# A change to a kernel

A Trainium2 kernel in Tile for eight cores. Each change is traced through the code before it is run; then its result is given, and at the end why.

## The inputs

From the reference program:

~~~python
D_MODEL = 1024
BATCH = 1
SEQ = 256
DEPTH = 2
POOL_WINDOWS = (2, 4, 8, 16)
N_POOL_GROUPS = 4
POOL_GROUP_DIM = 64
POOL_WIDTH = N_POOL_GROUPS * POOL_GROUP_DIM
DIFF_HEADS = 6
DIFF_HEAD_DIM = 64
DIFF_V_DIM = 2 * DIFF_HEAD_DIM
DIFF_QK = 2 * DIFF_HEADS * DIFF_HEAD_DIM
DIFF_WIDTH = DIFF_HEADS * DIFF_V_DIM
DIFF_QBLOCK = 128
CONV_CH = 256
CONV_WIDTH = 31
MOBA_HEADS = 6
MOBA_HEAD_DIM = 128
MOBA_WIDTH = MOBA_HEADS * MOBA_HEAD_DIM
MOBA_BLOCK = 256
MOBA_TOPK = 3
MOBA_QCHUNK = 16
MIX_WIDTH = POOL_WIDTH + DIFF_WIDTH
AB_IN = POOL_WIDTH + 2 * DIFF_QK + DIFF_WIDTH
CD_IN = 2 * CONV_CH + 3 * MOBA_WIDTH
D_FF = -(-8 * D_MODEL // (3 * 256)) * 256
N_AB = (DEPTH + 1) // 2
N_CD = DEPTH // 2
EPS = 1e-6
NEG = -1e30
kernel_name = "hybrid_pool_diffattn_conformer_moba_trunk"
_drawn_inputs = setup_float32
def setup_float32(seed: int = 0) -> dict:
    key = jax.random.key(0)
    ks = jax.random.split(key, 20)
    f32 = jnp.float32
    def nrm(k, shape, s):
        return jax.random.normal(k, shape, f32) * s
    return {
        "x": nrm(ks[0], (BATCH, SEQ, D_MODEL), 1.0),
        "norm_mix_g": 1.0 + nrm(ks[1], (DEPTH, D_MODEL), 0.02),
        "norm_ffn_g": 1.0 + nrm(ks[2], (DEPTH, D_MODEL), 0.02),
        "norm_final_g": 1.0 + nrm(ks[3], (D_MODEL,), 0.02),
        "ab_w_in": nrm(ks[4], (N_AB, D_MODEL, AB_IN), D_MODEL ** -0.5),
        "ab_w_out": nrm(ks[5], (N_AB, MIX_WIDTH, D_MODEL), MIX_WIDTH ** -0.5),
        "pool_w": nrm(ks[6], (N_AB, N_POOL_GROUPS, POOL_GROUP_DIM, POOL_GROUP_DIM), POOL_GROUP_DIM ** -0.5),
        "pool_scale": 1.0 + nrm(ks[7], (N_AB, POOL_WIDTH), 0.02),
        "diff_lambda": nrm(ks[8], (N_AB, 4, DIFF_HEAD_DIM), 0.1),
        "diff_subln_g": 1.0 + nrm(ks[9], (N_AB, DIFF_V_DIM), 0.02),
        "cd_w_in": nrm(ks[10], (N_CD, D_MODEL, CD_IN), D_MODEL ** -0.5),
        "cd_w_out": nrm(ks[11], (N_CD, MIX_WIDTH, D_MODEL), MIX_WIDTH ** -0.5),
        "conv_w": nrm(ks[12], (N_CD, CONV_WIDTH, CONV_CH), CONV_WIDTH ** -0.5),
        "conv_b": nrm(ks[13], (N_CD, CONV_CH), 0.02),
        "conv_ln_g": 1.0 + nrm(ks[14], (N_CD, CONV_CH), 0.02),
        "conv_ln_b": nrm(ks[15], (N_CD, CONV_CH), 0.02),
        "ffn_w_gate": nrm(ks[16], (DEPTH, D_MODEL, D_FF), D_MODEL ** -0.5),
        "ffn_w_up": nrm(ks[17], (DEPTH, D_MODEL, D_FF), D_MODEL ** -0.5),
        "ffn_w_down": nrm(ks[18], (DEPTH, D_FF, D_MODEL), D_FF ** -0.5),
    }
def setup_float32(seed=0):
    import zlib
    import numpy as np
    out = dict(_drawn_inputs(seed))
    spreads = {}
    factors = {'norm_ffn_g': 3.253,
     'norm_final_g': 3.013,
     'pool_scale': 7.182,
     'diff_subln_g': 3.933,
     'conv_b': 5.781,
     'conv_ln_g': 8.0,
     'conv_ln_b': 8.0}
    for name, (base, spread) in spreads.items():
        noise = np.random.default_rng([zlib.crc32(name.encode()), seed]).standard_normal(out[name].shape)
        drawn = base * np.exp(spread * noise) if base else spread * noise
        out[name] = __import__('jax').numpy.asarray(drawn.astype(out[name].dtype))
    for name, factor in factors.items():
        out[name] = (out[name] * factor).astype(out[name].dtype)
    return out
def setup_inputs():
    return {k: jnp.asarray(v).astype(jnp.bfloat16) for k, v in setup_float32(0).items()}
~~~

## The kernel

This version passes the check below.

~~~python
import heapq
import numpy as np
import ml_dtypes
import concourse.bass as bass
from concourse import mybir
AF = mybir.ActivationFunctionType
ALU = mybir.AluOpType
AX = mybir.AxisListType
BF = mybir.dt.bfloat16
F32 = mybir.dt.float32
ALL = ("core_a", "core_b", "hbm")
EPS = 1e-6
WINDOWS = (2, 4, 8, 16)
def input_shard_spec():
    return {
        "ab_w_out": (None, None, ALL),
        "cd_w_out": (None, None, ALL),
        "ffn_w_gate": (None, None, ALL),
        "ffn_w_up": (None, None, ALL),
        "ffn_w_down": (None, ALL, None),
    }
def _bf(a):
    return np.ascontiguousarray(a.astype(ml_dtypes.bfloat16))
def _consts():
    i = np.arange(128)
    ident = np.eye(128, dtype=np.float32)
    mask = np.where(i[None, :] <= i[:, None], 0.0, -1e30).astype(np.float32)
    c1 = _bf(np.concatenate([ident, mask], axis=1))
    bands = []
    s, t = i[:, None], i[None, :]
    for w in WINDOWS:
        inside = ((t - s) >= 0) & ((t - s) < w)
        first = np.where(inside, 1.0 / np.minimum(t + 1, w), 0.0) - ident
        own = np.where(inside, 1.0 / w, 0.0) - ident
        prev = np.where((t + 128 - s) < w, 1.0 / w, 0.0)
        bands += [first, own, prev]
    cband = _bf(np.concatenate(bands, axis=1))
    wide = np.zeros((128, 15 * 128), np.float32)
    wide[:, 7 * 128:8 * 128] = ident
    sel = np.zeros((128, 8, 128), np.float32)
    for p in range(128):
        for c in range(8):
            sel[p, c, (p % 16) * 8 + c] = 1.0
    same = (i[:, None] // 8 == i[None, :] // 8).astype(np.float32)
    spread = (np.arange(8)[:, None] == (i[None, :] % 8)).astype(np.float32)
    return dict(c1=c1, cband=cband, wide=_bf(wide), sel=_bf(sel.reshape(128, 1024)),
                same=np.ascontiguousarray(same), spread=_bf(spread))
LAM = 8.0
START = (1.0, 2.2)
WIN0, WIN0P = (9.0, 10.2), (7.0, 8.2)
DIAG = 12.0
AT = {"y0": (20.0, 22.0), "h0": (23.0, 25.0), "r0": (32.0, 35.0), "n0": (35.0, 38.0),
      "y1": (43.0, 46.0), "h1": (45.5, 49.0), "r1": (55.0, 58.0)}
def kernel(tc, ins, outs):
    nc = tc.nc
    groups = [list(range(8))]
    pid = nc.partition_id()
    cst = {k: nc.inline_tensor(v, name="cst_" + k) for k, v in _consts().items()}
    x = ins["x"][0]
    out = outs[0][0]
    from contextlib import ExitStack
    with ExitStack() as es:
        pool = es.enter_context(tc.sbuf_pool(name="sbuf", bufs=1))
        pa = es.enter_context(tc.psum_pool(name="pacc", bufs=2))
        p1 = es.enter_context(tc.psum_pool(name="pone", bufs=1))
        names = ["y0", "h0", "r0", "n0", "y1", "h1", "o"]
        land = {(n, X): pool.tile([128, 8, 128], BF, name=f"l_{n}_{X}") for n in names for X in (0, 1)}
        for X in (0, 1):
            land["r1", X] = pool.tile([128, 1024], BF, name=f"l_r1_{X}")
            for n in ("h0", "n0", "h1"):
                land[n + "s", X] = pool.tile([128, 8, 1], F32, name=f"l_{n}s_{X}")
        land["first", 0] = pool.tile([128, 8, 1], F32, name="l_first")
        xt = [pool.tile([128, 1024], BF, name=f"x{X}") for X in (0, 1)]
        c1 = pool.tile([128, 256], BF, name="c1")
        vr = pool.tile([8, 128], BF, name="vr")
        nc.sync.dma_start(out=xt[0][:], in_=x[0:128, :])
        nc.scalar.dma_start(out=vr[:], in_=ins["norm_mix_g"][0].rearrange("(k p) -> k p", p=128))
        nc.scalar.dma_start(out=c1[:], in_=cst["c1"][:, :])
        nc.sync.dma_start(out=xt[1][:], in_=x[128:256, :])
        keys = list(land)
        with tc.collective(replica_groups=groups, shared_outs=[land[k][:] for k in keys], sems=len(keys)) as cc:
            sem = dict(zip(keys, cc.sems))
            order = {mybir.EngineType.PE, mybir.EngineType.Activation, mybir.EngineType.DVE, mybir.EngineType.Pool,
                     mybir.EngineType.SP}
            def prog(role):
                with tc.manual_schedule(engines=order):
                    _role(nc, cc, sem, land, pool, pa, p1, ins, cst, xt, c1, vr, x, out, pid, role)
            with tc.If(pid >= 2) as a0:
                prog(2)
            with a0.Else():
                with tc.If(pid == 0) as a1:
                    prog(0)
                with a1.Else():
                    prog(1)
def _run(streams):
    heap = [(t, i, g) for i, (t, g) in enumerate(streams)]
    heapq.heapify(heap)
    while heap:
        t, i, g = heapq.heappop(heap)
        try:
            d = next(g)
        except StopIteration:
            continue
        t = max(t, d[0]) if isinstance(d, tuple) else t + d
        heapq.heappush(heap, (t, i, g))
def _role(nc, cc, sem, land, pool, pa, p1, ins, cst, xt, c1, vr, x, out, pid, role):
    attn = role == 2
    mm = nc.tensor.matmul
    T = nc.tensor.transpose
    act = nc.scalar.activation
    V = nc.vector
    G = nc.gpsimd
    nc.scalar.preload_act_table_set("exp_and_others")
    def sb(shape, dtype, name):
        return pool.tile(shape, dtype, name=name)
    def acc(X):
        return pa.tile([128, 512], F32, name=f"acc{X}")
    def tr(X):
        return p1.tile([128, 1024], BF, name=f"tr{X}")
    def st(X):
        return p1.tile([128, 512], F32, name=f"st{X}")
    def st16(X):
        return p1.tile([128, 1024], BF, name=f"st{X}")
    ident, mask = c1[:, 0:128], c1[:, 128:256]
    def own(src):
        return src[:, bass.ds(pid * 128, 128)] if attn else src[:, role * 128:(role + 1) * 128]
    def ld(dst, src):
        nc.sync.dma_start(out=dst, in_=src)
    def rows(src, k0, k1):
        return src[k0 * 128:k1 * 128, :].rearrange("(k p) f -> p k f", p=128)
    w0, w1 = ins["ab_w_in"][0], ins["cd_w_in"][0]
    NW0 = 384 if attn else 128
    NW1 = 384 if attn else 512
    win = [sb([128, 8, NW0], BF, "win0"), sb([128, 8, NW1], BF, "win1")]
    def load_win(l, k0, k1):
        w = (w0, w1)[l]
        if not attn:
            ld(win[l][:, k0:k1, :], rows(w[:, role * 128:(role + 1) * 128] if l == 0 else w[:, 0:512], k0, k1))
            return
        base = (256, 512)[l]
        for j in range(3):
            ld(win[l][:, k0:k1, j * 128:(j + 1) * 128], rows(w[:, bass.ds(pid * 128 + (base + j * 768 - 256), 128)], k0, k1))
    wo = [sb([128, 8, 128], BF, f"wo{l}") for l in (0, 1)]
    wg = [sb([128, 8, 352], BF, f"wg{l}") for l in (0, 1)]
    wu = [sb([128, 8, 352], BF, f"wu{l}") for l in (0, 1)]
    wd = [sb([128, 3, 1024], BF, f"wd{l}") for l in (0, 1)]
    def load_wo(l):
        for k in (0, 4):
            ld(wo[l][:, k:k + 4, :], rows(ins[("ab_w_out", "cd_w_out")[l]][0], k, k + 4))
    def load_gu(t, name, l, k0, k1, step):
        for k in range(k0, k1, step):
            ld(t[l][:, k:k + step, :], rows(ins[name][l], k, k + step))
    def load_wd(l):
        d = ins["ffn_w_down"][l]
        ld(wd[l][:, 0, :], d[0:128, :])
        ld(wd[l][:, 1, :], d[128:256, :])
        ld(wd[l][0:96, 2, :], d[256:352, :])
    NV = 4 if attn else 74
    load_win(0, 0, 4)
    load_win(0, 4, 8)
    vr2 = sb([NV, 128], BF, "vr2")
    if attn:
        lam_r = sb([128, 256], BF, "lam_r")
        ld(lam_r[:], ins["diff_lambda"][0].flatten().partition_broadcast(128))
    else:
        bands = sb([128, 2, 3, 128], BF, "bands")
        ld(bands[:], cst["cband"][:, role * 768:(role + 1) * 768].rearrange("p (g k t) -> p g k t", g=2, k=3))
        pw = sb([128, 128], BF, "pw")
        G.memset(pw[:], 0.0)
        for g in (0, 1):
            ld(pw[g * 64:(g + 1) * 64, g * 64:(g + 1) * 64], ins["pool_w"][0, 2 * role + g])
        for r0, n in ((4, "pool_scale"), (6, "conv_b"), (8, "conv_ln_g"), (10, "conv_ln_b")):
            ld(vr2[r0:r0 + 2, :], ins[n][:, :].rearrange("a (k p) -> (a k) p", p=128))
        ld(vr2[12:74, :], ins["conv_w"][0].rearrange("a (k p) -> (a k) p", p=128))
    ld(vr2[0:1, :], own(ins["norm_ffn_g"][0:1, :]))
    ld(vr2[1:2, :], own(ins["norm_mix_g"][1:2, :]))
    ld(vr2[2:3, :], own(ins["norm_ffn_g"][1:2, :]))
    ld(vr2[3:4, :], ins["diff_subln_g"][:, :])
    xc = sb([128, 2, 128], BF, "xc")
    ld(xc[:], (x[:, bass.ds(pid * 128, 128)] if attn else x[:, role * 128:(role + 1) * 128]).rearrange("(k p) f -> p k f", p=128))
    load_wo(0)
    load_gu(wg, "ffn_w_gate", 0, 0, 8, 4)
    load_gu(wu, "ffn_w_up", 0, 0, 8, 4)
    load_wd(0)
    er = sb([128, 1024], BF, "er")
    sel = sb([128, 8, 128], BF, "sel")
    same = sb([128, 128], F32, "same")
    spread = sb([8, 128], BF, "spread")
    g8 = sb([8, 128], BF, "g8")
    gates = []
    def gate(t):
        g = sb([1, 8], t.dtype, f"gate{len(gates)}")
        gates.append(g)
        ld(g[:], t[0:1, 0:8])
    def loads_a():
        load_win(1, 0, 4)
        load_win(1, 4, 8)
        load_wo(1)
        load_gu(wg, "ffn_w_gate", 1, 0, 4, 2)
    def loads_b():
        load_gu(wg, "ffn_w_gate", 1, 4, 8, 2)
        load_gu(wu, "ffn_w_up", 1, 0, 8, 2)
        ld(spread[:], cst["spread"][:, :])
        ld(g8[:], ins["norm_final_g"][:].rearrange("(c f) -> c f", f=128))
    def loads_c():
        wide = cst["wide"]
        ld(er[:], wide[:, bass.ds(896 - pid * 128, 1024)] if attn else wide[:, 896 - role * 128:1920 - role * 128])
        load_wd(1)
        ld(same[:], cst["same"][:, :])
        ld(sel[:], cst["sel"][:, :].rearrange("p (c m) -> p c m", c=8))
    ones = sb([128, 128], BF, "ones")
    V.memset(ones[:], 1.0)
    mhalf = sb([128, 1], F32, "mhalf")
    V.memset(mhalf[:], -0.5)
    identf = sb([128, 128], F32, "identf")
    vec = sb([128, 8], F32, "vec")
    vec2 = sb([128, NV], F32, "vec2")
    gf = sb([128, 128], F32, "gf")
    h = [sb([128, 128], F32, f"h{X}") for X in (0, 1)]
    if attn:
        qz = [sb([128, 2, 128], BF, f"qz{X}") for X in (0, 1)]
        for X in (0, 1):
            V.memset(qz[X][:], 0.0)
        gsub = sb([128, 1], F32, "gsub")
        nlam = sb([128, 1], F32, "nlam")
    else:
        diag = sb([128, 62, 128], BF, "diag")
        wh = sb([128, 62], BF, "wh")
        centre = sb([128, 2, 128], BF, "centre")
        onesf = sb([128, 128], F32, "onesf")
        Rall = sb([128, 256], F32, "Rall")
        lnh = sb([128, 4], F32, "lnh")
        V.memset(onesf[:], 1.0)
        V.memset(centre[:, 1, :], -1.0 / 256)
    def send(key, src, **pat):
        inc = cc.remote_dma_broadcast_einops(land[key][:], src, remote_sem=sem[key], **pat)
        cc.wait_inc(sem[key], inc, acquire=[land[key][:]])
    def gather(n, X, src):
        send((n, X), src, repeat="R p f -> S p R f")
    gather("first", 0, mhalf[:, 0:1])
    def powh(m, tag):
        r = sb([128, 1], F32, tag)
        G.tensor_tensor(r[:], m, mhalf[:], op=ALU.pow)
        return r
    def setup():
        vp = tr(0)
        T(vp[:, 0:8], vr[:], ident[0:8, 0:8])
        V.tensor_copy(vec[:], vp[:, 0:8])
        V.tensor_copy(identf[:], ident)
        if attn:
            yield (LAM,)
            lp = sb([128, 2, 64], F32, "lp")
            lr = lam_r[:].rearrange("p (a b c) -> p a b c", a=2, b=2)
            V.tensor_tensor(lp[:], lr[:, :, 0, :], lr[:, :, 1, :], op=ALU.mult)
            ls = sb([128, 2], F32, "ls")
            V.tensor_reduce(ls[:], lp[:], axis=AX.X, op=ALU.add)
            le = sb([128, 2], F32, "le")
            act(le[:], ls[:], AF.Exp)
            V.scalar_tensor_tensor(nlam[:], le[:, 1:2], -0.2, le[:, 0:1], op0=ALU.add, op1=ALU.subtract)
    def setup2(X):
        vp = st16(X)
        T(vp[:, 0:NV], vr2[:], ident[0:NV, 0:NV])
        V.tensor_copy(vec2[:], vp[:, 0:NV])
        yield 0.3
        for i in (0, 1):
            xcp = tr(X)
            T(xcp[:, 0:128], xc[:, i, :], ident)
            act(h[i][:], xcp[:, 0:128], AF.Copy)
        if attn:
            V.tensor_scalar(gsub[:], vec2[:, 3:4], 0.8, None, op0=ALU.mult)
            return
        V.tensor_scalar(wh[:], vec2[:, 12:74], 0.5, None, op0=ALU.mult)
        V.tensor_scalar(centre[:, 0, :], ident, -1.0 / 256, None, op0=ALU.add)
        V.tensor_scalar(lnh[:], vec2[:, 8:12], 0.5, None, op0=ALU.mult)
    def diags():
        for j in range(0, 62, 6):
            n = min(6, 62 - j)
            V.tensor_tensor(diag[:, j:j + n, :], ident.unsqueeze(1).to_broadcast([128, n, 128]),
                            wh[:, j:j + n].unsqueeze(2).to_broadcast([128, n, 128]), op=ALU.mult)
            yield 0.9
    def gains():
        gp = acc(1)
        mm(gp[:, 0:128], spread[:], g8[:], start=True, stop=True)
        act(gf[:], gp[:, 0:128], AF.Copy)
        yield 0.1
    kT, vS, qTs = [None, None], [None, None], [None, None]
    xT, uS = [None, None], [None, None]
    hb = {}
    def publish(n, X, p, col, last=False):
        hg = sb([128, 128], BF, f"hg_{n}{X}")
        V.tensor_scalar(hg[:], p, vec2[:, col:col + 1], None, op0=ALU.mult)
        gather(n, X, hg[:])
        yield 0.3
        sq = sb([128, 128], BF, f"sq_{n}{X}")
        act(sq[:], p, AF.Square)
        yield 0.3
        ss = acc(X)
        mm(ss[:, 0:1], sq[:], ones[:, 0:1], start=True, stop=True)
        yield 0.1
        s1 = sb([128, 1], F32, f"ss_{n}{X}")
        V.tensor_copy(s1[:], ss[:, 0:1])
        gather(n + "s", X, s1[:])
        yield 0.1
        if last:
            hb[X] = sb([128, 128], BF, f"hb{X}")
            act(hb[X][:], p, AF.Copy)
        else:
            V.tensor_copy(h[X][:], p)
    def half_rstd(n, X):
        j = sb([128, 8], F32, f"rj_{n}{X}")
        m = sb([128, 1], F32, f"rm_{n}{X}")
        V.tensor_scalar(j[:], land[n + "s", X][:].rearrange("p r b -> p (r b)"), 4.0 / 1024, 4.0 * EPS,
                        op0=ALU.mult, op1=ALU.add, accum_out=m[:])
        return powh(m[:], f"rr_{n}{X}")
    def l0_pre(X):
        sq = sb([128, 1024], BF, f"xsq{X}")
        ss = sb([128, 1], F32, f"xss{X}")
        act(sq[:], xt[X][:], AF.Square, accum_out=ss[:])
        yield 0.8
        ta, tb = tr(X), st16(X)
        for k in range(8):
            T((ta, tb)[k // 4][:, (k % 4) * 128:(k % 4 + 1) * 128], xt[X][:, k * 128:(k + 1) * 128], ident)
        m = sb([128, 1], F32, f"xm{X}")
        V.tensor_scalar(m[:], ss[:], 1.0 / 1024, EPS, op0=ALU.mult, op1=ALU.add)
        r = powh(m[:], f"xr{X}")
        yield 0.5
        o = xT[X] = sb([128, 8, 128], BF, f"xT{X}")
        V.tensor_tensor(o[:, 0:4, :], ta[:, 0:512].rearrange("p (k t) -> p k t", k=4),
                        vec[:, 0:4].unsqueeze(2).to_broadcast([128, 4, 128]), op=ALU.mult)
        for k in range(4, 8):
            act(o[:, k, :], tb[:, (k - 4) * 128:(k - 3) * 128], AF.Copy, scale=vec[:, k:k + 1])
        return r
    def qkv(X, src, l, rstd, qscale, kscale):
        w = win[l]
        p, pv = acc(X), acc(X)
        for k in range(8):
            mm(p[:, 0:256], src[:, k, :], w[:, k, 0:256], start=(k == 0), stop=(k == 7))
        yield 0.85
        for k in range(8):
            mm(pv[:, 0:128], src[:, k, :], w[:, k, 256:384], start=(k == 0), stop=(k == 7))
        r = rstd()
        qk = sb([128, 256], BF, f"qk{l}{X}")
        V.tensor_scalar(qk[:], p[:, 0:256], r[:], kscale, op0=ALU.mult, op1=ALU.mult)
        yield 0.45
        v = vS[X] = sb([128, 128], BF, f"v{l}{X}")
        if kscale == 1.0:
            act(v[:], pv[:, 0:128], AF.Copy, scale=r[:])
        else:
            V.tensor_scalar(v[:], pv[:, 0:128], r[:], kscale, op0=ALU.mult, op1=ALU.mult)
        tq, tk = tr(X), st16(X)
        T(tq[:, 0:128], qk[:, 0:128], ident)
        T(tk[:, 0:128], qk[:, 128:256], ident)
        yield 0.2
        kT[X] = sb([128, 128], BF, f"kT{l}{X}")
        V.tensor_copy(kT[X][:], tk[:, 0:128])
        if l == 1:
            qT = sb([128, 128], BF, f"qT{l}{X}")
            act(qT[:], tq[:, 0:128], AF.Copy, scale=qscale)
            qTs[X] = [qT[:]]
        else:
            for u in (0, 1):
                rs = slice(u * 64, (u + 1) * 64)
                act(qz[X][rs, u, :], tq[rs, 0:128], AF.Copy, scale=qscale)
            qTs[X] = [qz[X][:, u, :] for u in (0, 1)]
        yield 0.4
    def probs(X, subs, res):
        nk = 128 * (X + 1)
        ss = [acc(X) for _ in range(subs)]
        for u in range(subs):
            for kt in range(X + 1):
                o = ss[u][:, kt * 128:(kt + 1) * 128]
                if kt == X:
                    mm(o, ident, mask, start=True, stop=False)
                mm(o, qTs[X][u], kT[kt][:], start=(kt != X), stop=True)
        yield 0.25
        nm = sb([128, subs], F32, f"nm{subs}{X}")
        for u in reversed(range(subs)):
            V.tensor_reduce(nm[:, u:u + 1], ss[u][:, 0:nk], axis=AX.X, op=ALU.max, negate=True)
        yield 0.3
        for u in reversed(range(subs)):
            P = sb([128, nk], BF, f"P{subs}{u}{X}")
            sm = sb([128, 1], F32, f"sm{subs}{u}{X}")
            act(P[:], ss[u][:, 0:nk], AF.Exp, bias=nm[:, u:u + 1], accum_out=sm[:])
            res[:0] = [(P, sm)]
            yield 0.45
    def transposed(a, X, tag):
        n = X + 1
        t = tr(X)
        for j in range(n):
            T(t[:, j * 128:(j + 1) * 128], a[:, j * 128:(j + 1) * 128], ident)
        yield 0.2
        o = sb([128, n, 128], BF, tag)
        V.tensor_copy(o[:].rearrange("p a b -> p (a b)"), t[:, 0:n * 128])
        yield 0.25
        return o
    def l0_attn(X):
        r = yield from l0_pre(X)
        yield (WIN0[X],)
        yield from qkv(X, xT[X], 0, lambda: r, 0.125, 1.0)
        if X == 1:
            yield from setup2(X)
        res = []
        yield from probs(X, 2, res)
        (P0, s0), (P1, s1) = res
        nk = 128 * (X + 1)
        ri = sb([128, 1], F32, f"ri{X}")
        V.reciprocal(ri[:], s1[:])
        c = sb([128, 1], F32, f"cc{X}")
        V.scalar_tensor_tensor(c[:], ri[:], nlam[:], s0[:], op0=ALU.mult, op1=ALU.mult)
        a = sb([128, nk], BF, f"a{X}")
        V.scalar_tensor_tensor(a[:], P1[:], c[:], P0[:], op0=ALU.mult, op1=ALU.add)
        e0 = sb([128, 1], F32, f"e0{X}")
        V.scalar_tensor_tensor(e0[:], s0[:], EPS, s0[:], op0=ALU.mult, op1=ALU.mult)
        yield 0.7
        aT = yield from transposed(a, X, f"aT0{X}")
        o = st(X)
        for kt in range(X + 1):
            mm(o[:, 0:128], aT[:, kt, :], vS[kt][:], start=(kt == 0), stop=(kt == X))
        yield 0.2
        sq = sb([128, 128], BF, f"osq{X}")
        ss = sb([128, 1], F32, f"oss{X}")
        act(sq[:], o[:, 0:128], AF.Square, accum_out=ss[:])
        yield 0.35
        m = sb([128, 1], F32, f"om{X}")
        V.tensor_scalar(m[:], ss[:], 1.0 / 128, e0[:], op0=ALU.mult, op1=ALU.add)
        rr = powh(m[:], f"orr{X}")
        yield 0.8
        y = sb([128, 128], BF, f"y{X}")
        V.tensor_scalar(y[:], o[:, 0:128], rr[:], None, op0=ALU.mult)
        yield 0.3
        t = tr(X)
        T(t[:, 0:128], y[:], ident)
        yield 0.2
        yT = sb([128, 128], BF, f"yT0{X}")
        V.tensor_scalar(yT[:], t[:, 0:128], gsub[:], None, op0=ALU.mult)
        gather("y0", X, yT[:])
    def l0_pool(X):
        r = yield from l0_pre(X)
        yield (WIN0P[X],)
        p = acc(X)
        for k in range(8):
            mm(p[:, 0:128], xT[X][:, k, :], win[0][:, k, :], start=(k == 0), stop=(k == 7))
        yield 0.6
        u = uS[X] = sb([128, 128], BF, f"u{X}")
        V.tensor_scalar(u[:], p[:, 0:128], r[:], None, op0=ALU.mult)
        yield 0.4
        if X == 0:
            yield from setup2(X)
        dT = st(X)
        for g in (0, 1):
            cols = slice(g * 64, (g + 1) * 64)
            if X == 0:
                mm(dT[cols, 0:128], uS[0][:, cols], bands[:, g, 0, :], start=True, stop=True)
            else:
                mm(dT[cols, 0:128], uS[0][:, cols], bands[:, g, 2, :], start=True, stop=False)
                mm(dT[cols, 0:128], uS[1][:, cols], bands[:, g, 1, :], start=False, stop=True)
        yield 0.3
        d = sb([128, 128], BF, f"dT{X}")
        V.tensor_copy(d[:], dT[:, 0:128])
        yield 0.3
        yp = acc(X)
        mm(yp[:, 0:128], pw[:], d[:], start=True, stop=True)
        yield 0.2
        yT = sb([128, 128], BF, f"yT0{X}")
        V.tensor_scalar(yT[:], yp[:, 0:128], vec2[:, 4 + role:5 + role], None, op0=ALU.mult)
        gather("y0", X, yT[:])
    def out_proj(X, l):
        p = st(X)
        mm(p[:, 0:128], identf[:], h[X][:], start=True, stop=False)
        yield (AT[f"y{l}"][X],)
        Y = land[f"y{l}", X]
        for k in range(8):
            if l == 1 and k < 2:
                rhs = Y[:, 0:2, k * 64:(k + 1) * 64]
                o = p[:, 0:128].rearrange("p (a b) -> p a b", a=2)
            else:
                rhs, o = Y[:, k, :], p[:, 0:128]
            mm(o, wo[l][:, k, :], rhs, start=False, stop=(k == 7))
        yield 0.6
        yield from publish(f"h{l}", X, p[:, 0:128], 0 if l == 0 else 2, last=(l == 1))
    def ffn(X, l):
        yield (AT[f"h{l}"][X],)
        n = f"h{l}"
        H = land[n, X]
        g, u = acc(X), acc(X)
        for k in range(8):
            mm(g[:, 0:352], H[:, k, :], wg[l][:, k, :], start=(k == 0), stop=(k == 7))
        for k in range(8):
            mm(u[:, 0:352], H[:, k, :], wu[l][:, k, :], start=(k == 0), stop=(k == 7))
        yield 0.2
        rh = half_rstd(n, X)
        r2 = sb([128, 1], F32, f"r2{l}{X}")
        V.scalar_tensor_tensor(r2[:], rh[:], 2.0, rh[:], op0=ALU.mult, op1=ALU.mult)
        yield 1.0
        th = sb([128, 352], BF, f"th{l}{X}")
        act(th[:], g[:, 0:352], AF.Tanh, scale=rh[:])
        yield 0.6
        w = sb([128, 352], BF, f"fw{l}{X}")
        V.scalar_tensor_tensor(w[:], th[:], 1.0, g[:, 0:352], op0=ALU.add, op1=ALU.mult)
        yield 0.6
        a = sb([128, 352], BF, f"fa{l}{X}")
        V.scalar_tensor_tensor(a[:], w[:], r2[:], u[:, 0:352], op0=ALU.mult, op1=ALU.mult)
        yield 0.6
        t, t2 = tr(X), st16(X)
        for j in (0, 1):
            T(t[:, j * 128:(j + 1) * 128], a[:, j * 128:(j + 1) * 128], ident)
        T(t2[0:96, 0:128], a[:, 256:352], ident)
        yield 0.3
        aT = sb([128, 3, 128], BF, f"faT{l}{X}")
        V.tensor_copy(aT[:, 0:2, :].rearrange("p a b -> p (a b)"), t[:, 0:256])
        act(aT[0:96, 2, :], t2[0:96, 0:128], AF.Copy)
        yield 0.4
        kk = [128, 128, 96]
        part = sb([128, 8, 128], BF, f"part{l}{X}")
        pf = part[:].rearrange("p a b -> p (a b)")
        ps = [acc(X), acc(X)]
        for half in (0, 1):
            p = ps[half]
            c = slice(half * 512, half * 512 + 512)
            if l == 0:
                for dt in range(4):
                    cd = (half * 4 + dt) * 128
                    for j in range(3):
                        mm(p[:, dt * 128:(dt + 1) * 128], wd[l][0:kk[j], j, cd:cd + 128], aT[0:kk[j], j, :],
                           start=(j == 0), stop=(j == 2))
            else:
                mm(p[:], hb[X][:], er[:, c], start=True, stop=False)
                for j in range(3):
                    mm(p[:], aT[0:kk[j], j, :], wd[l][0:kk[j], j, c], start=False, stop=(j == 2))
        yield 0.8
        act(pf[:, 0:512], ps[0][:], AF.Copy)
        yield 0.6
        V.tensor_copy(pf[:, 512:1024], ps[1][:])
        if l == 0:
            send(("r0", X), part[:], rearrange="R p S f -> S p R f")
        else:
            send(("r1", X), pf, rearrange="R (S t) f -> S (R t) f")
    def reduce0(X):
        p = st(X)
        mm(p[:, 0:128], identf[:], h[X][:], start=True, stop=False)
        yield (AT["r0"][X],)
        R = land["r0", X]
        for k in range(8):
            mm(p[:, 0:128], ident, R[:, k, :], start=False, stop=(k == 7))
        yield 0.6
        yield from publish("n0", X, p[:, 0:128], 1)
    def l1_attn(X):
        yield (AT["n0"][X],)
        yield from qkv(X, land["n0", X], 1, lambda: half_rstd("n0", X), 128 ** -0.5, 2.0)
        res = []
        yield from probs(X, 1, res)
        ((P, sm),) = res
        ri = sb([128, 1], F32, f"ri1{X}")
        V.reciprocal(ri[:], sm[:])
        a = sb([128, 128 * (X + 1)], BF, f"a1{X}")
        V.tensor_scalar(a[:], P[:], ri[:], None, op0=ALU.mult)
        yield 0.4
        aT = yield from transposed(a, X, f"aT1{X}")
        o = st(X)
        for kt in range(X + 1):
            mm(o[:, 0:128], vS[kt][:], aT[:, kt, :], start=(kt == 0), stop=(kt == X))
        yield 0.2
        yT = sb([128, 128], BF, f"yT1{X}")
        V.tensor_copy(yT[:], o[:, 0:128])
        gather("y1", X, yT[:])
    def l1_conv(X):
        yield (AT["n0"][X],)
        t0 = X * 128 + role * 64
        lo = max(t0 - 30, 0)
        n, pad = t0 + 64 - lo, 30 - (t0 - lo)
        segs = []
        pos = lo
        while pos < t0 + 64:
            hx = pos // 128
            end = min((hx + 1) * 128, t0 + 64)
            segs.append((hx, pos - hx * 128, end - pos, pos - lo))
            pos = end
        pr = [acc(X), acc(X)]
        w = win[1]
        for c in (2, 3, 0, 1):
            for hx, s, m, o in segs:
                H = land["n0", hx]
                for k in range(8):
                    mm(pr[c // 2][:, (c % 2) * 94 + o:(c % 2) * 94 + o + m], w[:, k, c * 128:(c + 1) * 128],
                       H[:, k, s:s + m], start=(k == 0), stop=(k == 7))
        yield 0.5
        r = half_rstd("n0", X)
        yield 0.7
        dr = sb([128, 128], F32, f"cdr{X}")
        V.tensor_scalar(dr[:], ident, r[:], 2.0, op0=ALU.mult, op1=ALU.mult)
        yield 0.2
        rp = st(X)
        mm(rp[:, 0:128], onesf[:], dr[:], start=True, stop=True)
        yield 0.3
        act(Rall[:, X * 128:(X + 1) * 128], rp[:, 0:128], AF.Copy)
        yield 0.2
        Rb = Rall[:, lo:lo + n].unsqueeze(1).to_broadcast([128, 2, n])
        uv, bv = [p[:, 0:188].rearrange("p (c t) -> p c t", c=2)[:, :, 0:n] for p in pr]
        br = sb([128, 2, n], F32, f"cbr{X}")
        V.tensor_tensor(br[:], bv, Rb, op=ALU.mult)
        yield 0.3
        e = sb([128, 2, n], F32, f"ce{X}")
        act(e[:], br[:], AF.Tanh, scale=0.5)
        ur = sb([128, 2, n], F32, f"cur{X}")
        V.tensor_tensor(ur[:], uv, Rb, op=ALU.mult)
        yield 0.4
        hg = sb([128, 2, 94], BF, f"chg{X}")
        if pad:
            V.memset(hg[:, :, 0:pad], 0.0)
        V.scalar_tensor_tensor(hg[:, :, pad:94], e[:], 1.0, ur[:], op0=ALU.add, op1=ALU.mult)
        yield 0.4
        cp = [acc(X), acc(X)]
        for c in (0, 1):
            for j in range(31):
                mm(cp[c][:, 0:64], diag[:, 2 * j + c, :], hg[:, c, j:j + 64], start=(j == 0), stop=(j == 30))
        yield 1.0
        cb = sb([128, 2, 64], BF, f"cb{X}")
        act(cb[:, 0, :], cp[0][:, 0:64], AF.Identity, bias=vec2[:, 6:7])
        yield 0.9
        V.tensor_scalar(cb[:, 1, :], cp[1][:, 0:64], vec2[:, 7:8], None, op0=ALU.add)
        yield 0.3
        dp = acc(X)
        for c in (0, 1):
            for c2 in (c, 1 - c):
                mm(dp[:, c * 64:(c + 1) * 64], centre[:, 0 if c2 == c else 1, :], cb[:, c2, :], start=(c2 == c), stop=(c2 != c))
        yield 0.3
        dq = sb([128, 2, 64], BF, f"cdq{X}")
        act(dq[:].rearrange("p a b -> p (a b)"), dp[:, 0:128], AF.Square)
        yield 0.3
        va = st(X)
        for c in (0, 1):
            mm(va[0:64, 0:1], dq[:, c, :], ones[:, 0:1], start=(c == 0), stop=(c == 1))
        yield 0.2
        vm = sb([64, 1], F32, f"cvm{X}")
        V.tensor_scalar(vm[:], va[0:64, 0:1], 1.0 / 256, EPS, op0=ALU.mult, op1=ALU.add)
        rs = sb([64, 1], F32, f"crs{X}")
        G.tensor_tensor(rs[:], vm[:], mhalf[0:64, :], op=ALU.pow)
        yield 0.9
        ds = sb([64, 64], F32, f"cds{X}")
        V.tensor_scalar(ds[:], identf[0:64, 0:64], rs[:], None, op0=ALU.mult)
        yield 0.2
        rb = st(X)
        mm(rb[:, 0:64], onesf[0:64, :], ds[:], start=True, stop=True)
        yield 0.2
        rbs = sb([128, 64], F32, f"crbs{X}")
        act(rbs[:], rb[:, 0:64], AF.Copy)
        yield 0.2
        z = sb([128, 2, 64], F32, f"cz{X}")
        V.tensor_tensor(z[:], dp[:, 0:128].rearrange("p (c t) -> p c t", c=2), rbs[:].unsqueeze(1).to_broadcast([128, 2, 64]), op=ALU.mult)
        yield 0.3
        tz = sb([128, 2, 64], F32, f"ctz{X}")
        zh = sb([128, 2, 64], F32, f"czh{X}")
        for c in (0, 1):
            act(tz[:, c, :], z[:, c, :], AF.Tanh, scale=lnh[:, c:c + 1], bias=lnh[:, 2 + c:3 + c])
            V.tensor_scalar(zh[:, c, :], z[:, c, :], lnh[:, c:c + 1], lnh[:, 2 + c:3 + c], op0=ALU.mult, op1=ALU.add)
        yield 0.4
        yT = sb([128, 128], BF, f"yT1{X}")
        fl = lambda t: t[:].rearrange("p a b -> p (a b)")
        V.scalar_tensor_tensor(yT[:], fl(tz), 1.0, fl(zh), op0=ALU.add, op1=ALU.mult)
        gather("y1", X, yT[:])
    def final(X):
        yield (AT["r1"][X],)
        R = land["r1", X]
        p = st(X)
        for c in range(8):
            mm(p[:, 0:128], sel[:, c, :], R[:, c * 128:(c + 1) * 128], start=(c == 0), stop=(c == 7))
        yield 0.6
        sq = sb([128, 128], F32, f"zsq{X}")
        ss = sb([128, 1], F32, f"zss{X}")
        act(sq[:], p[:, 0:128], AF.Square, accum_out=ss[:])
        yield 0.3
        tot = acc(X)
        mm(tot[:, 0:1], same[:], ss[:], start=True, stop=True)
        yield 0.1
        m = sb([128, 1], F32, f"zm{X}")
        V.tensor_scalar(m[:], tot[:, 0:1], 1.0 / 1024, EPS, op0=ALU.mult, op1=ALU.add)
        r = powh(m[:], f"zr{X}")
        yield 0.7
        o = sb([128, 128], BF, f"o{X}")
        V.scalar_tensor_tensor(o[:], p[:, 0:128], r[:], gf[:], op0=ALU.mult, op1=ALU.mult)
        gather("o", X, o[:])
        if role == 0:
            ld(out[X * 128:(X + 1) * 128, :].flatten().rearrange("(R p f) -> p R f", R=8, p=128), land["o", X][:])
    def stream(X):
        yield from (l0_attn if attn else l0_pool)(X)
        yield from out_proj(X, 0)
        if X == 1:
            gate(h[1])
            loads_a()
        yield from ffn(X, 0)
        yield from reduce0(X)
        if X == 1:
            gate(h[1])
            loads_b()
        yield from (l1_attn if attn else l1_conv)(X)
        yield from out_proj(X, 1)
        if X == 1:
            gate(hb[1])
            loads_c()
            yield from gains()
        yield from ffn(X, 1)
        yield from final(X)
    streams = [(START[0], stream(0)), (START[1], stream(1)), (0.0, setup())]
    if not attn:
        streams.append((DIAG, diags()))
    _run(streams)
~~~

## The check

Each version is built for the chip and then run in the instruction-level simulator with its race detector on. The run must end, and the outputs must be finite and agree with the reference within bounds. A version can fail by a data race, a semaphore race, a deadlock, NaN or inf, wrong values, a read of memory that it has not written, or a refusal by the build. The simulator fills memory that was never written with NaN and refuses most reads of bytes that still belong to an earlier tile. Tile gives a tile its slot at its first write; tiles of one tag take their slots in the order in which the code first writes them, while other ready work may be reordered; a deadlock over slots is found when the kernel is built.

## Change 1, to the kernel above

~~~diff
--- before.py
+++ after.py
@@ -45,12 +45,12 @@
     spread = (np.arange(8)[:, None] == (i[None, :] % 8)).astype(np.float32)
     return dict(c1=c1, cband=cband, wide=_bf(wide), sel=_bf(sel.reshape(128, 1024)),
                 same=np.ascontiguousarray(same), spread=_bf(spread))
-LAM = 8.0
-START = (1.0, 2.2)
-WIN0, WIN0P = (9.0, 10.2), (7.0, 8.2)
-DIAG = 12.0
-AT = {"y0": (20.0, 22.0), "h0": (23.0, 25.0), "r0": (32.0, 35.0), "n0": (35.0, 38.0),
-      "y1": (43.0, 46.0), "h1": (45.5, 49.0), "r1": (55.0, 58.0)}
+LAM = 10.5
+START = (3.5, 4.3)
+WIN0, WIN0P = (6.5, 8.0), (9.0, 9.8)
+DIAG = 12.2
+AT = {"y0": (19.5, 21.0), "h0": (22.3, 24.0), "r0": (31.5, 34.0), "n0": (34.0, 36.6),
+      "y1": (43.0, 46.0), "h1": (45.5, 48.5), "r1": (54.5, 57.5)}
 def kernel(tc, ins, outs):
     nc = tc.nc
     groups = [list(range(8))]
@@ -132,13 +132,13 @@
     NW0 = 384 if attn else 128
     NW1 = 384 if attn else 512
     win = [sb([128, 8, NW0], BF, "win0"), sb([128, 8, NW1], BF, "win1")]
-    def load_win(l, k0, k1):
+    def load_win(l, k0, k1, js=(0, 1, 2)):
         w = (w0, w1)[l]
         if not attn:
             ld(win[l][:, k0:k1, :], rows(w[:, role * 128:(role + 1) * 128] if l == 0 else w[:, 0:512], k0, k1))
             return
         base = (256, 512)[l]
-        for j in range(3):
+        for j in js:
             ld(win[l][:, k0:k1, j * 128:(j + 1) * 128], rows(w[:, bass.ds(pid * 128 + (base + j * 768 - 256), 128)], k0, k1))
     wo = [sb([128, 8, 128], BF, f"wo{l}") for l in (0, 1)]
     wg = [sb([128, 8, 352], BF, f"wg{l}") for l in (0, 1)]
@@ -156,8 +156,13 @@
         ld(wd[l][:, 1, :], d[128:256, :])
         ld(wd[l][0:96, 2, :], d[256:352, :])
     NV = 4 if attn else 74
-    load_win(0, 0, 4)
-    load_win(0, 4, 8)
+    if attn:
+        load_win(0, 0, 4, (0, 1))
+        load_win(0, 4, 8, (0, 1))
+        load_win(0, 0, 8, (2,))
+    else:
+        load_win(0, 0, 4)
+        load_win(0, 4, 8)
     vr2 = sb([NV, 128], BF, "vr2")
     if attn:
         lam_r = sb([128, 256], BF, "lam_r")
@@ -226,6 +231,7 @@
     else:
         diag = sb([128, 62, 128], BF, "diag")
         wh = sb([128, 62], BF, "wh")
+        whf = sb([128, 62], F32, "whf")
         centre = sb([128, 2, 128], BF, "centre")
         onesf = sb([128, 128], F32, "onesf")
         Rall = sb([128, 256], F32, "Rall")
@@ -237,12 +243,16 @@
         cc.wait_inc(sem[key], inc, acquire=[land[key][:]])
     def gather(n, X, src):
         send((n, X), src, repeat="R p f -> S p R f")
+    def fill(t, n=1):
+        for _ in range(n):
+            mm(t[:, 0:512], ones[:], xt[0][:, 0:512], start=True, stop=True)
     gather("first", 0, mhalf[:, 0:1])
     def powh(m, tag):
         r = sb([128, 1], F32, tag)
         G.tensor_tensor(r[:], m, mhalf[:], op=ALU.pow)
         return r
     def setup():
+        fill(acc(0), 7)
         vp = tr(0)
         T(vp[:, 0:8], vr[:], ident[0:8, 0:8])
         V.tensor_copy(vec[:], vp[:, 0:8])
@@ -270,14 +280,16 @@
             V.tensor_scalar(gsub[:], vec2[:, 3:4], 0.8, None, op0=ALU.mult)
             return
         V.tensor_scalar(wh[:], vec2[:, 12:74], 0.5, None, op0=ALU.mult)
+        V.tensor_scalar(whf[:], vec2[:, 12:74], 0.5, None, op0=ALU.mult)
         V.tensor_scalar(centre[:, 0, :], ident, -1.0 / 256, None, op0=ALU.add)
         V.tensor_scalar(lnh[:], vec2[:, 8:12], 0.5, None, op0=ALU.mult)
     def diags():
-        for j in range(0, 62, 6):
-            n = min(6, 62 - j)
-            V.tensor_tensor(diag[:, j:j + n, :], ident.unsqueeze(1).to_broadcast([128, n, 128]),
-                            wh[:, j:j + n].unsqueeze(2).to_broadcast([128, n, 128]), op=ALU.mult)
-            yield 0.9
+        for j in range(0, 40, 4):
+            V.tensor_tensor(diag[:, j:j + 4, :], ident.unsqueeze(1).to_broadcast([128, 4, 128]),
+                            wh[:, j:j + 4].unsqueeze(2).to_broadcast([128, 4, 128]), op=ALU.mult)
+            for i in range(40 + j * 22 // 40, 40 + (j + 4) * 22 // 40):
+                act(diag[:, i, :], ident, AF.Copy, scale=whf[:, i:i + 1])
+            yield 0.65
     def gains():
         gp = acc(1)
         mm(gp[:, 0:128], spread[:], g8[:], start=True, stop=True)
@@ -315,27 +327,27 @@
     def l0_pre(X):
         sq = sb([128, 1024], BF, f"xsq{X}")
         ss = sb([128, 1], F32, f"xss{X}")
-        act(sq[:], xt[X][:], AF.Square, accum_out=ss[:])
-        yield 0.8
         ta, tb = tr(X), st16(X)
         for k in range(8):
             T((ta, tb)[k // 4][:, (k % 4) * 128:(k % 4 + 1) * 128], xt[X][:, k * 128:(k + 1) * 128], ident)
+        yield 0.6
+        o = xT[X] = sb([128, 8, 128], BF, f"xT{X}")
+        for k in range(4, 8):
+            act(o[:, k, :], tb[:, (k - 4) * 128:(k - 3) * 128], AF.Copy, scale=vec[:, k:k + 1])
+        act(sq[:], xt[X][:], AF.Square, accum_out=ss[:])
+        V.tensor_tensor(o[:, 0:4, :], ta[:, 0:512].rearrange("p (k t) -> p k t", k=4),
+                        vec[:, 0:4].unsqueeze(2).to_broadcast([128, 4, 128]), op=ALU.mult)
+        yield 0.6
         m = sb([128, 1], F32, f"xm{X}")
         V.tensor_scalar(m[:], ss[:], 1.0 / 1024, EPS, op0=ALU.mult, op1=ALU.add)
-        r = powh(m[:], f"xr{X}")
-        yield 0.5
-        o = xT[X] = sb([128, 8, 128], BF, f"xT{X}")
-        V.tensor_tensor(o[:, 0:4, :], ta[:, 0:512].rearrange("p (k t) -> p k t", k=4),
-                        vec[:, 0:4].unsqueeze(2).to_broadcast([128, 4, 128]), op=ALU.mult)
-        for k in range(4, 8):
-            act(o[:, k, :], tb[:, (k - 4) * 128:(k - 3) * 128], AF.Copy, scale=vec[:, k:k + 1])
-        return r
+        return powh(m[:], f"xr{X}")
     def qkv(X, src, l, rstd, qscale, kscale):
         w = win[l]
         p, pv = acc(X), acc(X)
         for k in range(8):
             mm(p[:, 0:256], src[:, k, :], w[:, k, 0:256], start=(k == 0), stop=(k == 7))
-        yield 0.85
+            if k % 4 == 3:
+                yield 0.5
         for k in range(8):
             mm(pv[:, 0:128], src[:, k, :], w[:, k, 256:384], start=(k == 0), stop=(k == 7))
         r = rstd()
@@ -366,6 +378,7 @@
     def probs(X, subs, res):
         nk = 128 * (X + 1)
         ss = [acc(X) for _ in range(subs)]
+        fill(ss[0])
         for u in range(subs):
             for kt in range(X + 1):
                 o = ss[u][:, kt * 128:(kt + 1) * 128]
@@ -385,6 +398,7 @@
             yield 0.45
     def transposed(a, X, tag):
         n = X + 1
+        fill(acc(X))
         t = tr(X)
         for j in range(n):
             T(t[:, j * 128:(j + 1) * 128], a[:, j * 128:(j + 1) * 128], ident)
@@ -466,6 +480,9 @@
         gather("y0", X, yT[:])
     def out_proj(X, l):
         p = st(X)
+        fill(p, 2)
+        yield 0.5
+        fill(p, 2)
         mm(p[:, 0:128], identf[:], h[X][:], start=True, stop=False)
         yield (AT[f"y{l}"][X],)
         Y = land[f"y{l}", X]
@@ -485,13 +502,17 @@
         g, u = acc(X), acc(X)
         for k in range(8):
             mm(g[:, 0:352], H[:, k, :], wg[l][:, k, :], start=(k == 0), stop=(k == 7))
-        for k in range(8):
-            mm(u[:, 0:352], H[:, k, :], wu[l][:, k, :], start=(k == 0), stop=(k == 7))
-        yield 0.2
+            if k % 4 == 3:
+                yield 0.7
+        for k in range(4):
+            mm(u[:, 0:352], H[:, k, :], wu[l][:, k, :], start=(k == 0), stop=False)
         rh = half_rstd(n, X)
         r2 = sb([128, 1], F32, f"r2{l}{X}")
         V.scalar_tensor_tensor(r2[:], rh[:], 2.0, rh[:], op0=ALU.mult, op1=ALU.mult)
-        yield 1.0
+        yield 0.7
+        for k in range(4, 8):
+            mm(u[:, 0:352], H[:, k, :], wu[l][:, k, :], start=False, stop=(k == 7))
+        yield 0.2
         th = sb([128, 352], BF, f"th{l}{X}")
         act(th[:], g[:, 0:352], AF.Tanh, scale=rh[:])
         yield 0.6
@@ -537,6 +558,7 @@
             send(("r1", X), pf, rearrange="R (S t) f -> S (R t) f")
     def reduce0(X):
         p = st(X)
+        fill(p, 2)
         mm(p[:, 0:128], identf[:], h[X][:], start=True, stop=False)
         yield (AT["r0"][X],)
         R = land["r0", X]
~~~

### Trace

1. The diff in order.
- Constants: START, WIN0, WIN0P, DIAG, AT and LAM. They set only the emission order in `_run`.
- `load_win`: gains `js`. The attention role loads column blocks 0 and 1 of win0, then block 2.
- `whf`: new F32 [128, 62], written in `setup2`.
- `fill`: matmuls of `ones` and `xt[0]` into 512 F32 columns of PSUM. Used in `setup` (acc0), `probs` (ss[0]), `transposed` (a fresh acc), `out_proj` and `reduce0` (st).
- `diags`: 40 slices on VectorE, 22 on ScalarE.
- `l0_pre`: transposes first, then the copies, the square and the rstd.
- `qkv` and `ffn`: extra yields, with the u accumulation split.

2. `load_win`. Calls (0,4,(0,1)), (0,8 half: 4,8,(0,1)) and (0,0,8,(2,)) cover k 0..7 for columns 0:256 and 256:384. `loads_a` keeps the default js of 0, 1, 2. All of win[0] has a writer before `qkv` is emitted.

3. `fill` as an operand and as a group. Is 512 F32 legal for one bank? 512 x 4 = 2048 bytes, the bank size the Trainium skill's PSUM page gives. `ones` is memset and `xt[0]` is loaded before any stream runs. In `out_proj` and `reduce0` each fill has `start=True`, and the identity matmul that follows also has `start=True`; by the same page that clears the bits of the bank and overwrites, so the filler does not add into columns 0:128. In `probs`, the X=0 group starts with `mm(o, ident, mask, start=True...)`; for X=1 each kt starts its own group. Filler columns that are left over are never read.

4. Do the fills block slots? acc tiles have two slots per X. `setup` takes one acc0 and ends its use with its own matmuls. In `transposed` the extra acc comes after the exponentials that read ss, all emitted earlier in the same stream. In `ffn`, g and, from its first write, u hold the acc slots over the new yields; only stream X asks for acc{X} then. `ps` follows the reads of g and u. The st tile held over the 0.5 yield belongs to the same stream. No wait leads back to itself.

5. `diags`. j=0: VectorE slices 0..3, ScalarE range(40, 42). j=20: 20..23, and 40+11=51 to 40+13=53. j=36: 36..39, and 40+19=59 to 62. All of 0..61 is written once. `whf`: pool stream 0 goes 3.5, 4.1, 4.7, then WIN0P 9.0, 9.6, 10.0 into `setup2`, then 10.3, when `whf` is written; DIAG is 12.2, later.

6. `l0_pre`. `vec` is written in `setup` at 0.0, before 4.1. `tb` is read by the four ScalarE copies, `ta` by VectorE, `ss` by the accumulate before `m`. The rstd is returned as before. Every read has a writer.

7. `ffn` split: u has k 0..3 with start at k=0 and stop False, then k 4..7 with stop at 7. g and u are separate tiles, so g's start does not clear u's bits. u is read only by `fa`, after both halves.

8. The constants decide which stream's lines are emitted first, so every value handed between streams needs its times added. Most important is `nlam`: written in `setup` after `yield (LAM,)`, read in `l0_attn` by `V.scalar_tensor_tensor(c[:], ri[:], nlam[:], s0[:], ...)`. Is it still written first?
- `setup` starts at 0.0, emits the filler and vec, and yields a tuple, so its second part is emitted at max(0, 10.5) = 10.5.
- Attention stream 0: START 3.5; `l0_pre` yields 0.6 and 0.6, giving 4.7; WIN0[0] gives 6.5.
- `qkv`: two loop yields of 0.5 (k=3, k=7) give 7.0 and 7.5; 0.45 gives 7.95; 0.2 gives 8.15; 0.4 gives 8.55. X is 0, so `setup2` is skipped.
- `probs`: 0.25 gives 8.8; 0.3 gives 9.1; two subs of 0.45 give 9.55 and 10.0.
- At 10.0 the generator resumes and emits `ri`, then `c` with `nlam[:]`, then `a` and `e0`, with no yield between them.

The heap pops 10.0 before 10.5. So the read of `nlam` is emitted ahead of its only write.

9. Does the passing code's order confirm the meaning of the times? There stream 0 goes 9.0, 9.85, 10.3, 10.5, 10.9, 11.15, 11.45, 11.9, 12.35 for `c`, with LAM at 8.0: write first. The change reverses the pair by 0.5.

10. Can anything restore the order? `nlam = sb([128, 1], F32, "nlam")` is allocated without a memset, unlike `qz`. No other line writes it. VectorE is listed in `manual_schedule(engines=order)`, and both read and write are on VectorE. Tile tracks dependencies from the traced order, so the later write is a write after read and cannot serve the earlier read. Six of the eight cores (pid >= 2) take this role.

11. The other cross-stream values. `gsub`: `setup2` of stream 1 is emitted at 8.0+0.5+0.5+0.45+0.2+0.4 = 10.05, `gsub` at 10.35; stream 0 reads it at about 13.0. `kT[0]` at 8.15 precedes stream 1's probs. Pool `uS[0]` at 9.6 precedes stream 1's use near 10.8. `Rall` X=0 at 35.7 precedes X=1's read near 38.3. `er` and `wd[1]` loads at about 47.4 precede ffn(0,1)'s use at 50.3. These hold.

12. Weighing. The one fault is certain on every schedule: on the attention cores `c` for X=0 takes `nlam` before any instruction has written it. The forecast is a read of never-written memory. If the read were let through, NaN would flow through `a` into the output; a refusal by the build is less likely, since every operand is legal.

Verdict before the run: it reads memory that it has not written, or goes out of bounds (chance of passing: 4 in 100).

### Result

The version read memory that it had not written, or went out of bounds.

~~~text
concourse.bass_interp.WorkerFailure: Worker process crashed during simulation: 3 (exit code 1), 5 (exit code 1), 6 (exit code 1)
Worker 3 raised RuntimeError: Attempt to read data for sbuf tensor nlam_201 (id: 62) accessed memory that's uninitialized
(The other workers' errors are in this exception's `raised`, and on stderr.)
~~~

## Trying a fix

Step 8 found it: `nlam_201` in worker 3's message is `nlam`, read at 10.0 but written at `LAM = 10.5`. That constant must fall between the maximum emitted at 9.1 and the read; 9.7 keeps the setup late. Step 11's other handovers show no like slip.

~~~diff
--- before.py
+++ after.py
@@ -46,5 +46,5 @@
     return dict(c1=c1, cband=cband, wide=_bf(wide), sel=_bf(sel.reshape(128, 1024)),
                 same=np.ascontiguousarray(same), spread=_bf(spread))
-LAM = 10.5
+LAM = 9.7
 START = (3.5, 4.3)
 WIN0, WIN0P = (6.5, 8.0), (9.0, 9.8)
~~~

At 9.7 the setup emits the products, the exponential and `nlam`, after stream 0's step at 9.55 and before its read at 10.0; stream 1 reads at about 11.8. These lines need only `lam_r` and take no PSUM slot, so no wait cycle arises and no space is added. The remaining risk is a second fault in the fillers or the split accumulation that the early stop hid; the bank and group rules favour them. Chance of passing: 91 in 100.

The patched version passed the check.

The pass confirms that `nlam` is now written before both reads, and the check found no second fault behind it; the patched version was not run on a chip. It cures the fault and gives up only part of `LAM`'s delay. By the same count, raising `WIN0[0]` a little above 7.0 should also serve, as long as `kT[0]`, written 1.65 after it, still precedes stream 1's use at 10.35; that was not run. "the maximum emitted at 9.1" is false: the reductions are emitted at 8.8, and 9.1 emits the first exponential. Nor "must" `LAM` exceed either; it need only precede the read.

## Why change 1 failed

The deciding rule is in the code: `_run` emits each stream's lines in order of the yielded times, and Tile takes its dependencies from that order, so a tile's only writer has to be emitted before its first reader. Before the change, an early `LAM` and a late `WIN0[0]` protected these lines. A chip would be harmed too, since the multiply by `nlam` would take whatever bytes lay in SBUF; what that would give is not run.

The trace in hindsight. The forecast was right, and steps 8 to 10 decided it. The recount agrees with the passing kernel's 12.35 in step 9 and with the times 10.35, 13.0, 47.4 and 50.3 in step 11. Step 6 is worded wrongly on `ss`: the square's accumulate writes it, and the line for `m` reads it. The message settles that the read is refused at `nlam`, rather than passed on as NaN, which step 12 had left open. The patched version has the fills, split loads and new yields unchanged, so what steps 2 to 7 conclude of them is borne out in the simulator only.

To carry over. When a change retimes generator streams that are merged by time, add up each stream's yields to the point where it reads a tile that another stream writes, and check that the write which the read needs is still emitted first.
